# A change to a kernel

A Trainium2 kernel in raw Bass for eight cores. Each change is traced through the code before it is run; then its result is given, and at the end why.

## The inputs

From the reference program:

~~~python
D_MODEL = 2048
BATCH = 1
SEQ = 256
DEPTH = 1
CHUNK = 64
N_META = 16
MIX_DIM = D_MODEL
MLA_HEADS = 8
D_NOPE = 128
D_ROPE = 64
D_QK = D_NOPE + D_ROPE
D_V = 128
Q_RANK = 384
KV_RANK = 512
ROPE_THETA = 10000.0
ATTN_DIM = MLA_HEADS * D_V
Q_BLOCK = 128
CONV_DIM = MIX_DIM - ATTN_DIM
CONV_WIDTH = 3
IN_DIM = Q_RANK + KV_RANK + D_ROPE + 3 * CONV_DIM
PEER_HEADS = 8
N_KEYS = 128
N_EXPERTS = N_KEYS * N_KEYS
D_KEY = 256
D_HALF = D_KEY // 2
PEER_TOPK = 16
PEER_BLOCK = 128
DEEPNORM_ALPHA = (2.0 * DEPTH) ** 0.25
DEEPNORM_BETA = (8.0 * DEPTH) ** -0.25
EPS = 1e-5
NEG_INF = -1e30
kernel_name = "hybrid_mla_shortconv_peer_deepnorm"
_drawn_inputs = setup_inputs
def setup_inputs(seed: int = 0) -> dict:
    key = jax.random.key(seed)
    ks = jax.random.split(key, 24)
    f32 = jnp.float32
    def nrm(k, shape, scale):
        return jax.random.normal(k, shape, f32) * scale
    def gain(k, shape):
        return 1.0 + 0.02 * jax.random.normal(k, shape, f32)
    return {
        "x": nrm(ks[0], (BATCH, SEQ, D_MODEL), 1.0),
        "meta_tokens": nrm(ks[1], (N_META, D_MODEL), 1.0),
        "ln0_g": gain(ks[2], (D_MODEL,)),
        "ln0_b": nrm(ks[3], (D_MODEL,), 0.02),
        "w_in": nrm(ks[4], (DEPTH, D_MODEL, IN_DIM), D_MODEL ** -0.5),
        "q_norm_g": gain(ks[5], (DEPTH, Q_RANK)),
        "kv_norm_g": gain(ks[6], (DEPTH, KV_RANK)),
        "w_uq": nrm(ks[7], (DEPTH, Q_RANK, MLA_HEADS * D_QK), Q_RANK ** -0.5),
        "w_ukv": nrm(ks[8], (DEPTH, KV_RANK, MLA_HEADS * (D_NOPE + D_V)), KV_RANK ** -0.5),
        "conv_w": nrm(ks[9], (DEPTH, CONV_WIDTH, CONV_DIM), CONV_WIDTH ** -0.5),
        "attn_out_g": gain(ks[10], (DEPTH, ATTN_DIM)),
        "conv_out_g": gain(ks[11], (DEPTH, CONV_DIM)),
        "w_o": nrm(ks[12], (DEPTH, MIX_DIM, D_MODEL), MIX_DIM ** -0.5 * DEEPNORM_BETA),
        "ln1_g": gain(ks[13], (DEPTH, D_MODEL)),
        "ln1_b": nrm(ks[14], (DEPTH, D_MODEL), 0.02),
        "peer_w_query": nrm(ks[15], (DEPTH, D_MODEL, PEER_HEADS * D_KEY), D_MODEL ** -0.5),
        "peer_sub_keys": nrm(ks[16], (DEPTH, 2, N_KEYS, D_HALF), D_HALF ** -0.5),
        "peer_u": nrm(ks[17], (DEPTH, N_EXPERTS, D_MODEL), D_MODEL ** -0.5),
        "peer_v": nrm(ks[18], (DEPTH, N_EXPERTS, D_MODEL), DEEPNORM_BETA),
        "ln2_g": gain(ks[19], (DEPTH, D_MODEL)),
        "ln2_b": nrm(ks[20], (DEPTH, D_MODEL), 0.02),
    }
def setup_inputs(seed=0):
    import zlib
    import numpy as np
    out = dict(_drawn_inputs(seed))
    spreads = {}
    factors = {}
    for name, (base, spread) in spreads.items():
        noise = np.random.default_rng([zlib.crc32(name.encode()), seed]).standard_normal(out[name].shape)
        drawn = base * np.exp(spread * noise) if base else spread * noise
        out[name] = __import__('jax').numpy.asarray(drawn.astype(out[name].dtype))
    for name, factor in factors.items():
        out[name] = (out[name] * factor).astype(out[name].dtype)
    return out
~~~

## The kernel

This version passes the check below. Parts that the changes do not touch are left out, as marked.

~~~python
from contextlib import ExitStack
import numpy as np
import concourse.bass as bass
from concourse import mybir
ALU = mybir.AluOpType
ACT = mybir.ActivationFunctionType
AX = mybir.AxisListType
F32 = mybir.dt.float32
U32 = mybir.dt.uint32
I32 = mybir.dt.int32
P = 128
CORES = 8
D = 2048
KT = D // P
SEQ, META = 256, 16
L = META + SEQ
T = SEQ // CORES
J = P // T
W = D // J
PREV = 2
# ... lines 21 to 23 left out
Q_RANK, KV_RANK = 384, 512
QT, KVT = Q_RANK // P, KV_RANK // P
HPG = HEADS // J
# ... lines 27 to 34 left out
PEER_HEADS, N_KEYS, D_HALF, TOPK = 8, 128, 128, 16
BATCHES = PEER_HEADS // J
TILES = BATCHES * TOPK
# ... lines 38 to 44 left out
RING = 15
PAIRS = RING // 2
# ... lines 47 to 52 left out
        self.at, self.width = {}, 0
# ... lines 54 to 56 left out
    def cut(self, array, name, parts=P):
        lo, n = self.at[name]
# ... lines 59 to 61 left out
ROWS = Columns(("ln0_g", W), ("ln0_b", W), ("kv_g", KV_RANK), ("q_g", Q_RANK), ("attn_g", HPG * D_V), ("mask", L),
               ("ln1_g", W), ("ln1_b", W), ("ln2_g", W), ("ln2_b", W))
MIDDLE = Columns(("key_cos", 3 * HALF), ("key_sin", 3 * HALF), ("q_cos", HALF), ("q_sin", HALF),
# ... lines 65 to 67 left out
def order_of_tokens(core):
    own = META + core * T
    first = list(range(own - PREV, own + T))
# ... lines 71 to 79 left out
    for t, (lo, n) in enumerate(KEY_TILES):
# ... lines 81 to 90 left out
X_ORDER = (2, 0, 1)
STREAM = ([("x", t) for t in X_ORDER]
          + [item for i in range(KT // 2) for item in (("ch", 2 * i), ("ch", 2 * i + 1), ("kvq", i))]
          + [("uq", k) for k in range(QT)] + [("b", k) for k in range(KT // 2)] + [("uk", k) for k in range(2)]
# ... lines 95 to 110 stand in the diff
    def sb(name, shape, dt=F32):
        return ctx.enter_context(nc.sbuf_tensor(name, shape, dt))
    def sem(name):
        return ctx.enter_context(nc.semaphore(name))
    with ctx:
        ring = sb("ring", [P, RING, D])
        early, middle = sb("early", [P, EARLY.width]), sb("middle", [P, MIDDLE.width])
        rows_sb = sb("rows_sb", [P, ROWS.width])
        hT = sb("hT", [P, KT * L])
        own_h = sb("own_h", [P, W])
# ... lines 121 to 125 left out
        ones, eps = sb("ones", [P, P]), sb("eps", [P, 1])
        y, tap = sb("y", [P, CT, T]), sb("tap", [P, CT, T])
        square = sb("square", [P, KV_RANK])
# ... lines 129 to 137 left out
        prob = sb("prob", [P, HPG * L])
# ... lines 139 to 146 left out
        bhl, bhlf = sb("bhl", [P, 2, TOPK], U32), sb("bhlf", [P, 2, TOPK])
        key = sb("key", [P, 2, TILES])
        row_f, rows, late_rows = sb("row_f", [P, TILES]), sb("rows", [P, TILES], U32), sb("late_rows", [P, 6], U32)
        gate, gsum = sb("gate", [P, TILES]), sb("gsum", [P, 4])
        dot, acted = sb("dot", [P, TILES, 2]), sb("acted", [P, TILES, 2])
        count_i, count = sb("count_i", [P, N_KEYS + TILES], I32), sb("count", [P, N_KEYS + TILES])
        id_sum, gate_sum, partner = sb("id_sum", [P, TILES]), sb("gate_sum", [P, TILES]), sb("partner", [P, TILES])
        lower, higher, paired = sb("lower", [P, TILES]), sb("higher", [P, TILES]), sb("paired", [P, TILES])
        skipped, keep, owned = sb("skipped", [P, TILES]), sb("keep", [P, TILES]), sb("owned", [P, TILES])
        partner_i, partner_token = sb("partner_i", [P, TILES], U32), sb("partner_token", [P, TILES])
        def reuse(buffer, *shapes):
            lo = 0
            for shape in shapes:
                n, names = int(np.prod(shape)), "abc"[:len(shape)]
                yield buffer[:, lo:lo + n].rearrange(f"p ({' '.join(names)}) -> p {' '.join(names)}",
                                                     **dict(zip(names, shape)))
                lo += n
            assert lo <= buffer.shape[1]
        resid, h1, h1_alpha, spread, mixing, sc, sc2, pqT, cand = reuse(
# ... lines 166 to 177 stand in the diff
        usb, = reuse(prob, (W,))
        meta_part, q_part = reuse(qp, (KV_RANK,), (Q_RANK + D_ROPE,))
        avT, = reuse(qp, (KVT, HPG * P))
        qp, = reuse(qp, (HPG, KV_RANK))
        pT, = reuse(pT, (2, HPG * P))
        prob, = reuse(prob, (HPG, L))
        hT = hT[:, :].rearrange("p (k n) -> p k n", k=KT)
        ckvT = ckvT[:, :].rearrange("p (m n) -> p m n", m=KVT)
# ... lines 186 to 192 stand in the diff
        landed = [sem(f"landed{s}") for s in range(RING)]
        gathered = [sem(f"gathered{s}") for s in range(PAIRS)]
        late_u_landed = [sem(f"late_u{g}_landed") for g in LATE]
# ... lines 196 to 198 left out
        used = {kind: sem(f"{kind}_used") for kind in ("ch", "kvq", "uq", "b", "uk", "uv", "wo", "pq", "u", "v")}
        vec_step = sem("vec_step")
# ... lines 201 to 225 left out
        pq_copied, pq_turned, pqT_copied, keyed, sc_copied = (sem("pq_copied"), sem("pq_turned"), sem("pqT_copied"),
                                                              sem("keyed"), sem("sc_copied"))
        best_shifted, gate_exped, rows_ready, gated = (sem("best_shifted"), sem("gate_exped"), sem("rows_ready"),
                                                       sem("gated"))
# ... lines 230 to 243 stand in the diff
            return ring[:, lo:lo + 2, :].rearrange("p s n -> p (s n)")
        def slot(kind, k, width=D):
# ... lines 246 to 259 stand in the diff
        def wait_gathered(eng, g):
            eng.wait_ge(gathered[g % PAIRS], 16 * (g // PAIRS + 1))
        def wait_slot_free(eng, n):
            if n >= RING:
                kind, k = STREAM[n - RING]
                if kind == "x":
                    eng.wait_ge(hT_odd, KT // 2)
                else:
                    eng.wait_ge(used[kind], k + 1)
        def wait_pair_free(eng, g):
            if g >= PAIRS:
                eng.wait_ge(used["v"], g - PAIRS + 1)
            else:
                latest = max(n for n in range(N_LOADS) if n % RING in (2 * g, 2 * g + 1))
                kind, k = STREAM[latest]
                eng.wait_ge(used[kind], k + 1)
        spread_banks = (0, 1, 2, 4, 5, 6, 7, 0, 1)
        assert len(spread_banks) == len(SPREADS)
        def ch_part(k, which, g):
# ... lines 279 to 290 stand in the diff
            for n in range(N_LOADS):
                kind, k = STREAM[n]
                wait_slot_free(sp, n)
                if kind == "x":
                    lo, rows_n = KEY_TILES[k]
                    sp.dma_start(ring[0:rows_n, n % RING, :], x_all[lo:lo + rows_n, :]).then_inc(landed[n % RING], 16)
                    if k == X_ORDER[-1]:
                        sp.dma_start(middle[:, :], middle_in[:, :]).then_inc(middle_loaded, 16)
                else:
                    src = weights[kind][k]
                    sp.dma_start(ring[:, n % RING, 0:src.shape[1]], src).then_inc(landed[n % RING], 16)
# ... lines 302 to 304 left out
        @block.gpsimd
        def _(pool):
            pool.wait_ge(early_loaded, 16)
# ... lines 308 to 364 stand in the diff
            gather(slot("v", LATE[1])[:, 0:D // 2], 4, late_rows[:, 3:4], last_v_landed[0])
# ... lines 366 to 374 stand in the diff
            def rows_of(j, n=T):
                return slice(j * n, (j + 1) * n)
            def fold_stats(bank, count, width):
# ... lines 378 to 380 left out
            def spread_rows(n):
                lo, w = SPREADS[n]
                if spread_banks[n] in spread_banks[:n]:
                    pe.wait_ge(rows_copied, spread_banks.index(spread_banks[n]) + 1)
# ... lines 385 to 601 left out
            def query(n):
                wait_landed(pe, "pq", n)
                batch, i = n // (KT // 2), n % (KT // 2)
                w = slot("pq", n).rearrange("p (k j n) -> p k j n", k=2, j=J)
                for kk in range(2):
                    k = 2 * i + kk
                    for j in range(J):
                        last = mm(ps[batch][rows_of(j), 0:2 * D_HALF], h1T[:, k % J, (k // J) * T:(k // J + 1) * T],
                                  w[:, kk, j], start=k == 0, stop=k == KT - 1)
                last.then_inc(used["pq"], 1)
            def turn_query(batch):
                pe.wait_ge(pq_copied, batch + 1)
                if batch:
                    pe.wait_ge(sc_copied, batch)
                for c in range(2):
                    last = nc.tensor.transpose(ps[3][:, c * P:(c + 1) * P], pq[:, c * D_HALF:(c + 1) * D_HALF], ident)
                last.then_inc(pq_turned, 1)
            def score_keys(batch):
                pe.wait_ge(pqT_copied, batch + 1)
                sub = MIDDLE.cut(middle, "sub_keys")
                for c in range(2):
                    last = mm(ps[3][:, (2 + c) * P:(3 + c) * P], pqT[:, c, :], sub[:, c * N_KEYS:(c + 1) * N_KEYS],
                              start=True, stop=True)
                last.then_inc(keyed, 1)
# ... lines 626 to 630 left out
            query(KT // 2)
            score_keys(0)
            pe.wait_ge(spread_ready, 1)
# ... lines 634 to 701 stand in the diff
                    pe.wait_ge(next_to_last_v_landed, 16)
                else:
                    wait_gathered(pe, g)
                for j in range(J):
                    mm(out_most[rows_of(j), :], mixing[:, g, :], v_part(g, j, 0, 3), start=False, stop=False)
# ... lines 707 to 714 stand in the diff
            g = TILES - 1
            pe.wait_ge(mixing_ready, g + 1)
            pe.wait_ge(last_v_landed[0], 16)
# ... lines 718 to 726 left out
            last.then_inc(used["v"], 1)
            fold_stats(3, 2, J * 2 * BN)
        @block.scalar
        def _(act):
            act.dma_start(early[:, :], early_in[:, :]).then_inc(early_loaded, 16)
            act.dma_start(row_chunks[:, :], rows_in[:, :]).then_inc(rows_loaded, 16)
            def copy_rows(n):
                lo, w = SPREADS[n]
                act.wait_ge(rows_spread, n + 1)
                nc.scalar.copy(rows_sb[:, lo:lo + w], ps[spread_banks[n]][:, 0:w]).then_inc(rows_copied, 1)
# ... lines 737 to 743 left out
            for n, (t, copies) in enumerate(zip(X_ORDER, (range(0, 5), range(5, 7), range(7, 9)))):
                deviation(n + 1, t, KEY_TILES[t][1])
                if t == 0:
                    act.wait_ge(ln0_scaled, 1)
                    nc.scalar.activation(slot("x", 0), slot("x", 0), ACT.Identity, scale=ln0_scale[:, 0, 0:1],
                                         bias=ln0_scale[:, 0, 1:2]).then_inc(x_normed_act, 1)
# ... lines 750 to 753 left out
            for k in range(0, KT, 2):
                act.wait_ge(h_turned, k + 1)
                nc.scalar.activation(hT[:, k, :], ps[4 + k % 4][:, 0:L], ACT.Identity, scale=g0[:, k:k + 1],
                                     bias=b0[:, k:k + 1]).then_inc(hT_even, 1)
            def mean_square(src, dim, col, done, parts=P):
                nc.scalar.activation(square[0:parts, 0:src.shape[-1]], src, ACT.Square, scale=float(dim) ** -0.5,
                                     accum_out=mean_sq[0:parts, col:col + 1]).then_inc(done, 1)
# ... lines 761 to 789 left out
            for i in range(HPG):
                act.wait_ge(shifted, i + 1)
                nc.scalar.activation(prob[:, i, :], prob[:, i, :], ACT.Exp, bias=smx[:, i, 1:2], scale=SCALE,
                                     accum_out=smx[:, i, 2:3]).then_inc(exped, 1)
# ... lines 794 to 805 left out
            nc.scalar.copy(h1T[:, 0:2, :], ps[2][:, 0:2 * P].rearrange("p (m n) -> p m n", m=2)).then_inc(h1T_act, 1)
            def queries(batch):
                act.wait_ge(used["pq"], (batch + 1) * KT // 2)
                if batch:
                    act.wait_ge(pq_turned, batch)
                nc.scalar.copy(pq[:, :], ps[batch][:, 0:2 * D_HALF]).then_inc(pq_copied, 1)
                act.wait_ge(pq_turned, batch + 1)
                if batch:
                    act.wait_ge(keyed, batch)
                nc.scalar.copy(pqT, ps[3][:, 0:2 * P].rearrange("p (c n) -> p c n", c=2)
                               ).then_inc(pqT_copied, 1)
            def softmax_gate(batch):
                act.wait_ge(best_shifted, batch + 1)
                nc.scalar.activation(gate[:, batch * TOPK:(batch + 1) * TOPK], best[:, :], ACT.Exp, bias=gsum[:, 0:1], scale=1.0,
                                     accum_out=gsum[:, 1:2]).then_inc(gate_exped, 1)
            queries(0)
            act.wait_ge(h1_spread, 1)
            for j in range(J):
                nc.scalar.copy(h1_rows[:, j * 512:(j + 1) * 512], ps[4 + j][:, :]).then_inc(h1_copied, 1)
            softmax_gate(0)
            queries(1)
# ... lines 827 to 854 stand in the diff
            act.wait_ge(out_ready, 2)
            act.dma_start(out[:, W // 2:], resid[:, W // 2:]).then_inc(stored, 16)
        @block.vector
        def _(dve):
            steps = [0]
            def step(ins):
                steps[0] += 1
                ins.then_inc(vec_step, 1)
            def settle():
                dve.wait_ge(vec_step, steps[0])
            def link(ins):
                step(ins)
                settle()
# ... lines 868 to 1046 left out
            def pick(batch):
# ... lines 1048 to 1054 left out
                grid = [P, TOPK, TOPK]
# ... lines 1056 to 1059 left out
                if batch:
                    dve.wait_ge(gated, batch)
                top16(best[:, :], bi[:, :], cand, cand2)
                settle()
                nc.vector.tensor_scalar(gsum[:, 0:1], best[:, 0:1], -1.0, None, ALU.mult).then_inc(best_shifted, 1)
# ... lines 1065 to 1067 left out
                iota = MIDDLE.cut(middle, "iota").unsqueeze(1)
                pairs = [P, 2 * TOPK, TOPK]
                link(nc.vector.tensor_tensor(hot[:, :, :, :].rearrange("p c k n -> p (c k) n"), iota.to_broadcast(pairs),
                                             bhlf[:, :, :].rearrange("p c k -> p (c k)").unsqueeze(2).to_broadcast(pairs),
                                             ALU.is_equal))
                for c in range(2):
                    step(nc.vector.tensor_tensor(hot[:, c], hot[:, c], tif[:, c, :].unsqueeze(1).to_broadcast(grid),
# ... lines 1075 to 1087 stand in the diff
                shape = [P, TOPK, T]
# ... lines 1089 to 1152 stand in the diff
            step(ts(late_rows[:, 2:3], row_f[:, LATE[0]:LATE[1]], 2.0, 1.0, ALU.mult, ALU.add))
            step(ts(late_rows[:, 3:4], row_f[:, LATE[1]:TILES], 4.0, 2.0, ALU.mult, ALU.add))
            for h in range(2):
                step(ts(late_rows[:, 4 + h:5 + h], row_f[:, LATE[1]:TILES], 8.0, float(6 + h), ALU.mult, ALU.add))
# ... lines 1157 to 1177 stand in the diff
            link(nc.vector.bn_stats(own_stats[:, BN:2 * BN], out_rest))
            spread_own(2 * BN)
            block_norm(resid, out_rows, ROWS.cut(rows_sb, "ln2_g"), ROWS.cut(rows_sb, "ln2_b"), 3, 2, out_ready, 2 * BN,
                       pieces=2)
# ... lines 1182 to 1193 left out
        for c, (lo, w) in enumerate(SPREADS):
# ... lines 1195 to 1217 left out
    shared.update(peer_uv=np.concatenate([a["peer_u"][0], quarters_first], axis=1))
    positions = np.concatenate([a["meta_tokens"], a["x"][0]], axis=0)
    maps = []
    for core in range(CORES):
# ... lines 1222 to 1236 left out
    return np.concatenate(parts, axis=0)[None]
~~~

## The check

Each version is built for the chip and then run in the instruction-level simulator with its race detector on. The run must end, and the outputs must be finite and agree with the reference within bounds. A version can fail by a data race, a semaphore race, a deadlock, NaN or inf, wrong values, a read of memory that it has not written, or a refusal by the build. The simulator fills memory that was never written with NaN and refuses most reads of bytes that still belong to an earlier tile.

## Change 1, to the kernel above

~~~diff
--- before.py
+++ after.py
@@ -95,16 +95,14 @@
           + [("uv", k) for k in range(2)] + [("wo", k) for k in range(KT)] + [("pq", k) for k in range(KT)])
 N_LOADS = len(STREAM)
 LATE = (TILES - 2, TILES - 1)
-OWNERS = tuple(range(2, LATE[0] - 1, 2))
-KEPT = PAIRS
-OTHERS = tuple(g for g in range(KEPT, TILES) if g not in OWNERS)
-ENTRIES = tuple(sorted(OWNERS + OTHERS))
-RANK = {g: n for n, g in enumerate(OWNERS + OTHERS)}
+KEPT, FIRST_OWNER, LAST_OWNER, PERIOD = 10, 8, 27, 3
+ENTRIES = tuple(range(FIRST_OWNER, TILES))
+OWNERS = tuple(g for g in ENTRIES if g <= LAST_OWNER and (g - FIRST_OWNER) % PERIOD < PERIOD - 1)
 N_ENTRIES, N_OWNERS = len(ENTRIES), len(OWNERS)
-FIRST_BATCH = sum(g < TOPK for g in ENTRIES)
-KEPT_OWNERS = sum(g < KEPT for g in OWNERS)
+KEPT_OWNERS = KEPT - FIRST_OWNER
+FIRST_BATCH = TOPK - FIRST_OWNER
+UNSKIPPED_DOTS = 4
 ID0 = 8192.0
-GROUPS = N_ENTRIES // 4
 PLACE = {item: n for n, item in enumerate(STREAM)}
 def build(nc, x_all, early_in, rows_in, middle_in, weights, peer_uv, out):
     ctx = ExitStack()
@@ -166,12 +164,13 @@
             hT, (W,), (W,), (W,), (J, P), (TILES, T), (2, N_KEYS), (2, N_KEYS), (2, P), (TOPK * TOPK,))
         hot, cand2, pq = reuse(ckvT, (2, TOPK, TOPK), (TOPK * TOPK,), (2 * D_HALF,))
         h1T, gate_rows = reuse(qpT, (J, P), (N_OWNERS, T))
-        token_rows, = reuse(own_h, (N_OWNERS, T))
-        key2, = reuse(prob, (2, 2 * N_KEYS))
+        key_distance, = reuse(own_h, (4, N_KEYS))
+        key2_places = ([prob[:, n * 2 * N_KEYS:(n + 1) * 2 * N_KEYS] for n in range(2)]
+                       + [square[:, n * 2 * N_KEYS:(n + 1) * 2 * N_KEYS] for n in range(2)])
         table = tap[:, :, :].rearrange("p c t -> p (c t)")
         h1_rows = rows_sb[:, 0:D]
         key1T_places = ([ckv[:, t, :] for t in range(3)] + [qp[:, n * 512:(n + 1) * 512] for n in range(2)]
-                        + [rows_sb[:, D + n * 512:D + (n + 1) * 512] for n in range(2)])
+                        + [rows_sb[:, D:D + 512]])
         iota, mine = count[:, 0:N_KEYS], count[:, N_KEYS:N_KEYS + TILES]
         row_chunks, row_blocks = square[0:ROW_PARTS, :], ckv[0:ROW_PARTS, :, :].rearrange("p t n -> p (t n)")
         csb, = reuse(pT, (W,))
@@ -186,7 +185,7 @@
         qpT = qpT[:, :].rearrange("p (m n) -> p m n", m=KVT)
         psum = ctx.enter_context(nc.psum_tensor("psum", [P, 8 * 512], F32))
         ps = [psum[:, b * 512:(b + 1) * 512] for b in range(8)]
-        spread_rows_psum = psum[:, 4 * 512:8 * 512]
+        partner_h1 = psum[:, 4 * 512:8 * 512]
         out_rows = psum[:, QUARTER_W:QUARTER_W + W]
         out_most, out_rest = out_rows[:, 0:MOST_W], out_rows[:, MOST_W:W]
         ident, same_token = EARLY.cut(early, "ident"), EARLY.cut(early, "same_token")
@@ -230,14 +229,13 @@
         gelu_done, mixing_ready = sem("gelu_done"), sem("mixing_ready")
         most_done = sem("most_done")
         counted, count_ready, h1_copied = sem("counted"), sem("count_ready"), sem("h1_copied")
-        keys_ready, key1_made = sem("keys_ready"), sem("key1_made")
-        key2_made = {batch: sem(f"key2_made{batch}") for batch in range(BATCHES)}
+        keys_ready, key_distant, key2_made = sem("keys_ready"), sem("key_distant"), sem("key2_made")
+        key1_made = {batch: sem(f"key1_made{batch}") for batch in range(BATCHES)}
         tabled, key1_turned, key1T_copied = sem("tabled"), sem("key1_turned"), sem("key1T_copied")
         table_copied, looked_up, lookup_read = sem("table_copied"), sem("looked_up"), sem("lookup_read")
         token_rows_ready, token_rows_turned = sem("token_rows_ready"), sem("token_rows_turned")
-        token_rowsT_copied, gate_rows_ready = sem("token_rowsT_copied"), sem("gate_rows_ready")
-        partner_h1_ready, partner_weighed = sem("partner_h1_ready"), sem("partner_weighed")
-        mixing_joined = sem("mixing_joined")
+        token_rowsT_copied, mixing_joined = sem("token_rowsT_copied"), sem("mixing_joined")
+        partner_h1_ready = sem("partner_h1_ready")
         out_ready, stored = sem("out_ready"), sem("stored")
         def pair(g):
             lo = 2 * (g % PAIRS)
@@ -246,14 +244,15 @@
             if kind in ("u", "v"):
                 return pair(k)[:, 0:D] if kind == "u" else pair(k)[:, D:2 * D]
             return ring[:, PLACE[kind, k] % RING, 0:width]
-        first_pass_out = ring[:, RING - 1, :]
+        spare_slot = ring[:, RING - 1, :]
+        token_rows = spare_slot[:, 0:N_OWNERS * P].rearrange("p (i n) -> p i n", i=N_OWNERS)
         def key1(n):
-            if n < FIRST_BATCH:
-                return square[:, (n % 4) * N_KEYS:(n % 4 + 1) * N_KEYS]
-            return first_pass_out[:, (n - FIRST_BATCH) * N_KEYS:(n - FIRST_BATCH + 1) * N_KEYS]
+            at = (n - FIRST_BATCH) % TOPK
+            return spare_slot[:, at * N_KEYS:(at + 1) * N_KEYS]
         def key1T(n):
             return key1T_places[n // 4][:, (n % 4) * P:(n % 4 + 1) * P]
-        token_rowsT = key1T_places[0]
+        def token_rowsT(i):
+            return key1T_places[i // 4][:, (i % 4) * P:(i % 4 + 1) * P]
         def wait_landed(eng, kind, k):
             n = PLACE[kind, k]
             eng.wait_ge(landed[n % RING], 16 * (n // RING + 1))
@@ -279,12 +278,6 @@
             return slot("ch", k).rearrange("p (w g n) -> p w g n", w=2, g=2)[:, which, g]
         def kvq_part(k, lo, n):
             return slot("kvq", k // 2, 2 * KV_W).rearrange("p (k n) -> p k n", k=2)[:, k % 2, lo:lo + n]
-        def make_key2(engine, n):
-            g = ENTRIES[n]
-            for c, weight in enumerate((mine, gate)):
-                engine.tensor_scalar(key2[:, n % 2, c * N_KEYS:(c + 1) * N_KEYS], iota, key[:, 1, g:g + 1],
-                                     weight[:, g:g + 1], ALU.is_equal, ALU.mult
-                                     ).then_inc(key2_made[g // TOPK], 1)
         block = ctx.enter_context(nc.Block())
         @block.sync
         def _(sp):
@@ -308,57 +301,31 @@
             nc.gpsimd.tensor_copy(row_blocks[:, 0:ROW_PARTS * T].rearrange("p (c t) -> p c t", t=T),
                                   ident[0:ROW_PARTS, 0:ROW_PARTS].unsqueeze(2).to_broadcast([ROW_PARTS, ROW_PARTS, T])
                                   ).then_inc(blocks_made, 1)
-            def number(lo, tiles, step, first):
-                nc.gpsimd.iota(count_i[:, N_KEYS + lo:N_KEYS + lo + step * (tiles - 1) + 1:step], [[P, tiles]],
-                               base=int(ID0) + P * first, channel_multiplier=1).then_inc(counted, 1)
+            def number(tiles, first):
+                lo, step, n = N_KEYS + tiles[0], tiles[1] - tiles[0], len(tiles)
+                nc.gpsimd.iota(count_i[:, lo:lo + step * (n - 1) + 1:step], [[P, n]], base=int(ID0) + P * first,
+                               channel_multiplier=1).then_inc(counted, 1)
             nc.gpsimd.iota(count_i[:, :], [[1, N_KEYS + TILES]], base=0, channel_multiplier=0).then_inc(counted, 1)
             pool.wait_ge(counted, 1)
-            number(OWNERS[0], N_OWNERS, 2, 0)
-            number(OTHERS[0], len(OTHERS) - 2, 2, N_OWNERS)
-            number(LATE[0], 2, 1, N_ENTRIES - 2)
-            pool.wait_ge(counted, 4)
+            number(OWNERS[0:2], 0)
+            number(OWNERS[2::2], 2)
+            number(OWNERS[3::2], 2 + len(OWNERS[2::2]))
+            number(tuple(range(FIRST_OWNER + 2, LAST_OWNER + 2, PERIOD)), N_OWNERS)
+            number(tuple(range(LAST_OWNER + 2, TILES)), N_ENTRIES - (TILES - LAST_OWNER - 2))
+            pool.wait_ge(counted, 6)
             nc.gpsimd.tensor_copy(count[:, :], count_i[:, :]).then_inc(count_ready, 1)
             def gather(o, pieces, index, done):
-                table = peer_uv.rearrange("e (h n) -> (e h) n", h=pieces) if pieces > 1 else peer_uv[:, :]
-                pool.indirect_dma_start(o, None, table, bass.IndirectOffsetOnAxis(ap=index, axis=0),
+                source = peer_uv.rearrange("e (h n) -> (e h) n", h=pieces) if pieces > 1 else peer_uv[:, :]
+                pool.indirect_dma_start(o, None, source, bass.IndirectOffsetOnAxis(ap=index, axis=0),
                                         bounds_check=pieces * N_KEYS * N_KEYS - 1, oob_is_err=False).then_inc(done, 16)
-            def gather_pair(g):
+            for g in range(LATE[0]):
+                if g == 0:
+                    pool.wait_ge(rows_ready, 1)
+                elif g == KEPT:
+                    pool.wait_ge(rows_ready, 2)
                 wait_pair_free(pool, g)
                 gather(pair(g), 1, rows[:, g:g + 1], gathered[g % PAIRS])
-            pool.wait_ge(rows_ready, 1)
-            for g in range(KEPT):
-                gather_pair(g)
-            def make_key1(n):
-                g = ENTRIES[n]
-                nc.gpsimd.tensor_scalar(key1(n), iota, key[:, 0, g:g + 1], None, ALU.is_equal).then_inc(key1_made, 1)
-            pool.wait_ge(count_ready, 1)
-            pool.wait_ge(gated, 1)
-            for n in range(FIRST_BATCH):
-                if n >= 4:
-                    pool.wait_ge(key1_turned, n - 3)
-                make_key1(n)
-                if n >= 2:
-                    pool.wait_ge(tabled, n - 1)
-                make_key2(nc.gpsimd, n)
-            latest = max(n for n in range(N_LOADS) if n % RING == RING - 1)
-            pool.wait_ge(used[STREAM[latest][0]], STREAM[latest][1] + 1)
-            pool.wait_ge(keys_ready, 2)
-            for n in range(FIRST_BATCH, N_ENTRIES):
-                make_key1(n)
-            def join_mixing(g):
-                i = OWNERS.index(g)
-                pool.wait_ge(mixing_ready, g + 1)
-                pool.wait_ge(partner_weighed, i + 1)
-                nc.gpsimd.tensor_tensor(mixing[:, g, :], mixing[:, g, :], gate_rows[:, i, :], ALU.add
-                                        ).then_inc(mixing_joined, 1)
-            pool.wait_ge(rows_ready, 2)
-            for g in range(KEPT, LATE[0]):
-                if g - PAIRS in OWNERS:
-                    join_mixing(g - PAIRS)
-                gather_pair(g)
             for i, g in enumerate(LATE):
-                if g - PAIRS in OWNERS:
-                    join_mixing(g - PAIRS)
                 wait_pair_free(pool, g)
                 gather(slot("u", g), 2, late_rows[:, i:i + 1], late_u_landed[i])
             gather(slot("v", LATE[0]), 2, late_rows[:, 2:3], next_to_last_v_landed)
@@ -366,9 +333,6 @@
             for h in range(2):
                 lo = (2 + h) * D // 4
                 gather(slot("v", LATE[1])[:, lo:lo + D // 4], 8, late_rows[:, 4 + h:5 + h], last_v_landed[1 + h])
-            for g in OWNERS:
-                if g > LATE[1] - PAIRS:
-                    join_mixing(g)
         @block.tensor
         def _(pe):
             mm = nc.tensor.matmul
@@ -634,68 +598,72 @@
             for j in range(J):
                 last = mm(ps[4 + j][:, :], spread[:, j, :], h1, start=True, stop=True)
             last.then_inc(h1_spread, 1)
-            for n in range(KT // 2 + 1, KT):
-                query(n)
-            turn_query(1)
-            score_keys(1)
             def add_to_table(n):
-                pe.wait_ge(key1_made, n + 1)
                 batch = ENTRIES[n] // TOPK
-                pe.wait_ge(key2_made[batch], 2 * (n + 1 - batch * FIRST_BATCH))
-                mm(ps[2][:, 0:2 * N_KEYS], key1(n), key2[:, n % 2, :], start=n == 0, stop=n == N_ENTRIES - 1
+                pe.wait_ge(key1_made[batch], n + 1 - batch * FIRST_BATCH)
+                pe.wait_ge(key2_made, 2 * (n + 1))
+                mm(ps[2][:, 0:2 * N_KEYS], key1(n), key2_places[n % 4], start=n == 0, stop=n == N_ENTRIES - 1
                    ).then_inc(tabled, 1)
-            def turn_key1(n):
                 group = n // 4
-                if n % 4 == 0 and group >= 3:
-                    pe.wait_ge(key1T_copied, group - 2)
-                nc.tensor.transpose(ps[4 + group % 3][:, (n % 4) * P:(n % 4 + 1) * P], key1(n), ident
+                if n % 4 == 0 and group >= 4:
+                    pe.wait_ge(key1T_copied, group - 3)
+                nc.tensor.transpose(ps[4 + group % 4][:, (n % 4) * P:(n % 4 + 1) * P], key1(n), ident
                                     ).then_inc(key1_turned, 1)
             def look_up(n):
                 pe.wait_ge(key1T_copied, n // 4 + 1)
                 if n >= 2:
                     pe.wait_ge(lookup_read, n - 1)
                 width = 2 * N_KEYS if ENTRIES[n] in OWNERS else N_KEYS
-                mm(ps[(3, 7)[n % 2]][:, 0:width], key1T(n), table[:, 0:width], start=True, stop=True
+                mm(ps[2 + n % 2][:, 0:width], key1T(n), table[:, 0:width], start=True, stop=True
                    ).then_inc(looked_up, 1)
+            for n in range(KT // 2 + 1, KT - 1):
+                query(n)
             pe.wait_ge(h1_copied, J)
-            for n in range(FIRST_BATCH):
+            for n in range(FIRST_BATCH // 2):
                 add_to_table(n)
-                turn_key1(n)
-            for n in range(FIRST_BATCH, N_ENTRIES):
+            query(KT - 1)
+            turn_query(1)
+            score_keys(1)
+            for n in range(FIRST_BATCH // 2, N_ENTRIES):
                 add_to_table(n)
-            pe.wait_ge(table_copied, 1)
-            pe.wait_ge(sc_copied, 2)
-            for n in range(FIRST_BATCH):
-                look_up(n)
-            for n in range(FIRST_BATCH, N_ENTRIES):
-                turn_key1(n)
-            for n in range(FIRST_BATCH, N_ENTRIES):
-                look_up(n)
             mm(out_most, ident, h1_alpha[:, 0:MOST_W], start=True, stop=False)
             mm(out_rest, ident, h1_alpha[:, MOST_W:W], start=True, stop=False)
             def v_part(g, j, lo, n):
                 return slot("v", g).rearrange("p (q j n) -> p j q n", q=4, j=J)[:, j, lo:lo + n]
             def turn_token_rows():
-                pe.wait_ge(token_rows_ready, 1)
-                for i in range(0, N_OWNERS, J):
-                    n = min(J, N_OWNERS - i)
-                    last = nc.tensor.transpose(ps[3][0:n * T, i // J * P:(i // J + 1) * P],
-                                               token_rows[:, i:i + n, :].rearrange("p i t -> p (i t)"), ident)
-                last.then_inc(token_rows_turned, 1)
-                pe.wait_ge(token_rowsT_copied, 1)
+                pe.wait_ge(token_rows_ready, 2)
+                for i in range(N_OWNERS):
+                    group = i // 4
+                    if i % 4 == 0 and group >= 2:
+                        pe.wait_ge(token_rowsT_copied, group - 1)
+                    nc.tensor.transpose(ps[2 + group % 2][:, (i % 4) * P:(i % 4 + 1) * P], token_rows[:, i, :], ident
+                                        ).then_inc(token_rows_turned, 1)
             def spread_partner_h1(i):
                 if i:
                     pe.wait_ge(used["u"], OWNERS[i - 1] + 1)
+                else:
+                    pe.wait_ge(token_rowsT_copied, -(-N_OWNERS // 4))
                 for j in range(J):
-                    last = mm(ps[4 + j][:, :], token_rowsT[rows_of(i % J), i // J * P:(i // J + 1) * P],
-                              h1_rows[rows_of(i % J), j * 512:(j + 1) * 512], start=True, stop=True)
+                    last = mm(ps[4 + j][:, :], token_rowsT(i)[rows_of(j), :], h1_rows[rows_of(j), j * 512:(j + 1) * 512],
+                              start=True, stop=True)
                 last.then_inc(partner_h1_ready, 1)
             for g in range(TILES - 1):
-                if g == OWNERS[0]:
+                if g == UNSKIPPED_DOTS - 1:
+                    pe.wait_ge(table_copied, 1)
+                    pe.wait_ge(sc_copied, 2)
+                    look_up(0)
+                    look_up(1)
+                elif g == UNSKIPPED_DOTS:
+                    for n in range(2, N_ENTRIES):
+                        look_up(n)
                     turn_token_rows()
+                elif g == OWNERS[0] - 1:
                     spread_partner_h1(0)
                 if g in OWNERS:
-                    pe.wait_ge(mixing_joined, OWNERS.index(g) + 1)
+                    i = OWNERS.index(g)
+                    if i + 1 < N_OWNERS:
+                        spread_partner_h1(i + 1)
+                    pe.wait_ge(mixing_joined, i + 1)
                 else:
                     pe.wait_ge(mixing_ready, g + 1)
                 if g in LATE:
@@ -707,8 +675,6 @@
                 for j in range(J):
                     last = mm(out_rest[rows_of(j), :], mixing[:, g, :], v_part(g, j, 3, 1), start=False, stop=False)
                 last.then_inc(used["v"], 1)
-                if g in OWNERS[:-1]:
-                    spread_partner_h1(OWNERS.index(g) + 1)
                 if g == LATE[0] - 1:
                     for n in range(WARM_MATMULS):
                         mm(ps[2][:, 0:W // 2], ident, h1_alpha[:, 0:W // 2], start=True, stop=True)
@@ -827,28 +793,35 @@
             softmax_gate(1)
             def copy_key1T(group):
                 act.wait_ge(key1_turned, 4 * (group + 1))
-                nc.scalar.copy(key1T_places[group], ps[4 + group % 3][:, :]).then_inc(key1T_copied, 1)
+                nc.scalar.copy(key1T_places[group], ps[4 + group % 4][:, :]).then_inc(key1T_copied, 1)
             for group in range(FIRST_BATCH // 4):
+                copy_key1T(group)
+            act.wait_ge(keys_ready, 2)
+            act.wait_ge(count_ready, 1)
+            for n in range(FIRST_BATCH, N_ENTRIES):
+                g, i = ENTRIES[n], n - FIRST_BATCH
+                nc.scalar.activation(key_distance[:, i % 2, :], iota, ACT.Abs, scale=-1.0, bias=key[:, 0, g:g + 1]
+                                     ).then_inc(key_distant, 1)
+                act.wait_ge(key_distant, i + 1)
+                nc.scalar.activation(key1(n), key_distance[:, i % 2, :], ACT.Relu, scale=-1.0, bias=ones[:, 0:1]
+                                     ).then_inc(key1_made[1], 1)
+            for group in range(FIRST_BATCH // 4, N_ENTRIES // 4):
                 copy_key1T(group)
             act.wait_ge(tabled, N_ENTRIES)
             nc.scalar.copy(table, ps[2][:, 0:2 * N_KEYS]).then_inc(table_copied, 1)
-            for group in range(FIRST_BATCH // 4, GROUPS):
-                copy_key1T(group)
             for g in range(TILES):
-                if g == OWNERS[0]:
-                    act.wait_ge(token_rows_turned, 1)
-                    nc.scalar.copy(token_rowsT, ps[3][:, :]).then_inc(token_rowsT_copied, 1)
+                if g == UNSKIPPED_DOTS:
+                    for group in range(-(-N_OWNERS // 4)):
+                        n = min(4, N_OWNERS - 4 * group)
+                        act.wait_ge(token_rows_turned, 4 * group + n)
+                        nc.scalar.copy(key1T_places[group][:, 0:n * P], ps[2 + group % 2][:, 0:n * P]
+                                       ).then_inc(token_rowsT_copied, 1)
                 act.wait_ge(used["u"], g + 1)
                 n = 2 if g in OWNERS else 1
                 nc.scalar.activation(acted[:, g, 0:n], dot[:, g, 0:n], ACT.Gelu).then_inc(gelu_done, 1)
                 act.wait_ge(gelu_done, g + 1)
                 if g % TOPK == 0:
                     act.wait_ge(gated, g // TOPK + 1)
-                if g in OWNERS:
-                    i = OWNERS.index(g)
-                    act.wait_ge(gate_rows_ready, 1)
-                    nc.scalar.activation(gate_rows[:, i, :], gate_rows[:, i, :], ACT.Copy, scale=acted[:, g, 1:2]
-                                         ).then_inc(partner_weighed, 1)
                 nc.scalar.activation(mixing[:, g, :], mixing[:, g, :], ACT.Copy, scale=acted[:, g, 0:1]
                                      ).then_inc(mixing_ready, 1)
             deviation(5, 3)
@@ -1075,13 +1048,12 @@
                                                  ALU.mult))
                 settle()
                 tiles = slice(batch * TOPK, (batch + 1) * TOPK)
-                link(nc.vector.tensor_reduce(key[:, :, tiles], hot[:, :, :, :], AX.X, ALU.add))
-                step(nc.vector.scalar_tensor_tensor(out=row_f[:, tiles], in0=key[:, 0, tiles], scalar=float(N_KEYS),
+                nc.vector.tensor_reduce(key[:, :, tiles], hot[:, :, :, :], AX.X, ALU.add).then_inc(keys_ready, 1)
+                dve.wait_ge(keys_ready, batch + 1)
+                link(nc.vector.scalar_tensor_tensor(out=row_f[:, tiles], in0=key[:, 0, tiles], scalar=float(N_KEYS),
                                                     in1=key[:, 1, tiles], op0=ALU.mult, op1=ALU.add))
-                settle()
                 if batch == 0:
                     nc.vector.tensor_copy(rows[:, 0:KEPT], row_f[:, 0:KEPT]).then_inc(rows_ready, 1)
-                nc.vector.tensor_scalar(gsum[:, 3:4], gsum[:, 0:1], 0.0, None, ALU.mult).then_inc(keys_ready, 1)
                 dve.wait_ge(gate_exped, batch + 1)
                 link(nc.vector.reciprocal(gsum[:, 2:3], gsum[:, 1:2]))
                 link(nc.vector.tensor_scalar(gate[:, tiles], gate[:, tiles], gsum[:, 2:3], None, ALU.mult))
@@ -1089,64 +1061,77 @@
                 nc.vector.tensor_tensor(mixing[:, batch * TOPK:(batch + 1) * TOPK, :],
                                         same_token[:, 0:T].unsqueeze(1).to_broadcast(shape),
                                         gate[:, tiles].unsqueeze(2).to_broadcast(shape), ALU.mult).then_inc(gated, 1)
+            def make_key2(n):
+                g = ENTRIES[n]
+                if n >= 4:
+                    dve.wait_ge(tabled, n - 3)
+                for c, weight in enumerate((mine, gate)):
+                    nc.vector.tensor_scalar(key2_places[n % 4][:, c * N_KEYS:(c + 1) * N_KEYS], iota, key[:, 1, g:g + 1],
+                                            weight[:, g:g + 1], ALU.is_equal, ALU.mult).then_inc(key2_made, 1)
             pick(0)
+            dve.wait_ge(count_ready, 1)
+            for n in range(FIRST_BATCH):
+                g = ENTRIES[n]
+                nc.vector.tensor_scalar(key1(n), iota, key[:, 0, g:g + 1], None, ALU.is_equal
+                                        ).then_inc(key1_made[0], 1)
+                make_key2(n)
             pick(1)
-            dve.wait_ge(count_ready, 1)
             for n in range(FIRST_BATCH, N_ENTRIES):
-                dve.wait_ge(tabled, n - 1)
-                make_key2(nc.vector, n)
-            def wait_u(g):
+                make_key2(n)
+            def weigh(g):
                 if g in LATE:
                     dve.wait_ge(late_u_landed[g - LATE[0]], 16)
                 else:
                     wait_gathered(dve, g)
-            def weigh(g):
-                wait_u(g)
-                last = g not in OWNERS
+                owner = g in OWNERS
                 ins = nc.vector.scalar_tensor_tensor(
-                    out=slot("u", g) if last else first_pass_out, in0=slot("u", g),
+                    out=spare_slot if owner else slot("u", g), in0=slot("u", g),
                     scalar=1.0 if g < KEPT else keep[:, g:g + 1], in1=h1_rows, op0=ALU.mult, op1=ALU.mult,
                     accum_out=dot[:, g, 0:1])
-                if last:
+                if not owner:
                     ins.then_inc(used["u"], 1)
                 else:
                     step(ins)
-                    dve.wait_ge(partner_h1_ready, OWNERS.index(g) + 1)
-                    settle()
-                    nc.vector.scalar_tensor_tensor(
-                        out=slot("u", g), in0=slot("u", g), scalar=1.0, in1=spread_rows_psum, op0=ALU.mult, op1=ALU.mult,
-                        accum_out=dot[:, g, 1:2]).then_inc(used["u"], 1)
+            def weigh_for_partner(g):
+                dve.wait_ge(partner_h1_ready, OWNERS.index(g) + 1)
+                settle()
+                nc.vector.scalar_tensor_tensor(
+                    out=slot("u", g), in0=slot("u", g), scalar=1.0, in1=partner_h1, op0=ALU.mult, op1=ALU.mult,
+                    accum_out=dot[:, g, 1:2]).then_inc(used["u"], 1)
             dve.wait_ge(h1_copied, J)
-            for g in range(OWNERS[0]):
+            for g in range(UNSKIPPED_DOTS):
                 weigh(g)
             link(nc.vector.memset(id_sum[:, :], 0.0))
             for n, g in enumerate(ENTRIES):
                 dve.wait_ge(looked_up, n + 1)
-                found = ps[(3, 7)[n % 2]]
                 sums = ((id_sum, 0), (gate_sum, N_KEYS)) if g in OWNERS else ((id_sum, 0),)
                 for total, lo in sums:
-                    ins = nc.vector.scalar_tensor_tensor(out=cand2[:, 0:N_KEYS], in0=iota, scalar=key[:, 1, g:g + 1],
-                                                         in1=found[:, lo:lo + N_KEYS], op0=ALU.is_equal, op1=ALU.mult,
-                                                         accum_out=total[:, g:g + 1])
+                    ins = nc.vector.scalar_tensor_tensor(out=key_distance[:, 2 * (n % 2) + lo // N_KEYS, :], in0=iota,
+                                                         scalar=key[:, 1, g:g + 1],
+                                                         in1=ps[2 + n % 2][:, lo:lo + N_KEYS], op0=ALU.is_equal,
+                                                         op1=ALU.mult, accum_out=total[:, g:g + 1])
                     if total is sums[-1][0]:
                         ins.then_inc(lookup_read, 1)
-                        dve.wait_ge(lookup_read, n + 1)
                     else:
-                        link(ins)
+                        step(ins)
+                if n:
+                    dve.wait_ge(lookup_read, n)
+            dve.wait_ge(lookup_read, N_ENTRIES)
+            settle()
             tt, stt, ts = nc.vector.tensor_tensor, nc.vector.scalar_tensor_tensor, nc.vector.tensor_scalar
             owned_from, skip_from = ID0 + P * N_OWNERS, ID0 + P * KEPT_OWNERS
             link(tt(partner[:, :], id_sum[:, :], mine, ALU.subtract))
             step(ts(paired[:, :], partner[:, :], ID0, None, ALU.is_ge))
             step(tt(lower[:, :], partner[:, :], mine, ALU.min))
-            link(tt(higher[:, :], partner[:, :], mine, ALU.max))
+            step(tt(higher[:, :], partner[:, :], mine, ALU.max))
+            step(tt(skipped[:, :], partner[:, :], mine, ALU.is_lt))
+            step(tt(owned[:, :], partner[:, :], mine, ALU.is_gt))
+            step(nc.vector.tensor_copy(partner_i[:, :], partner[:, :]))
+            settle()
             link(stt(out=paired[:, :], in0=higher[:, :], scalar=2 * ID0, in1=paired[:, :], op0=ALU.is_lt, op1=ALU.mult))
             link(stt(out=paired[:, :], in0=higher[:, :], scalar=skip_from, in1=paired[:, :], op0=ALU.is_ge, op1=ALU.mult))
             link(stt(out=paired[:, :], in0=lower[:, :], scalar=owned_from, in1=paired[:, :], op0=ALU.is_lt, op1=ALU.mult))
-            step(tt(skipped[:, :], partner[:, :], mine, ALU.is_lt))
-            step(tt(owned[:, :], partner[:, :], mine, ALU.is_gt))
-            settle()
-            step(tt(skipped[:, :], skipped[:, :], paired[:, :], ALU.mult))
-            link(tt(owned[:, :], owned[:, :], paired[:, :], ALU.mult))
+            link(tt(skipped[:, :], skipped[:, :], paired[:, :], ALU.mult))
             link(stt(out=row_f[:, KEPT:], in0=skipped[:, KEPT:], scalar=float(N_KEYS * N_KEYS), in1=row_f[:, KEPT:],
                      op0=ALU.mult, op1=ALU.add))
             step(ts(late_rows[:, 0:2], row_f[:, LATE[0]:TILES], 2.0, None, ALU.mult))
@@ -1157,21 +1142,40 @@
             settle()
             nc.vector.tensor_copy(rows[:, KEPT:], row_f[:, KEPT:]).then_inc(rows_ready, 1)
             step(ts(keep[:, :], skipped[:, :], -1.0, 1.0, ALU.mult, ALU.add))
-            link(nc.vector.tensor_copy(partner_i[:, :], partner[:, :]))
+            step(tt(owned[:, :], owned[:, :], paired[:, :], ALU.mult))
             link(ts(partner_i[:, :], partner_i[:, :], T - 1, None, ALU.bitwise_and))
             link(nc.vector.tensor_copy(partner_token[:, :], partner_i[:, :]))
             link(stt(out=partner_token[:, :], in0=partner_token[:, :], scalar=1.0, in1=owned[:, :], op0=ALU.add,
                      op1=ALU.mult))
-            owners = slice(OWNERS[0], OWNERS[-1] + 1, 2)
-            grid = [P, N_OWNERS, T]
-            tt(token_rows, iota[:, 1:T + 1].unsqueeze(1).to_broadcast(grid),
-               partner_token[:, owners].unsqueeze(2).to_broadcast(grid), ALU.is_equal).then_inc(token_rows_ready, 1)
-            link(tt(gate_sum[:, owners], gate_sum[:, owners], gate[:, owners], ALU.subtract))
-            dve.wait_ge(token_rows_ready, 1)
-            tt(gate_rows, token_rows, gate_sum[:, owners].unsqueeze(2).to_broadcast(grid), ALU.mult
-               ).then_inc(gate_rows_ready, 1)
-            for g in range(OWNERS[0], TILES):
+            half = N_OWNERS // 2
+            def owners(array, c):
+                lo = FIRST_OWNER + c
+                return array[:, lo:lo + PERIOD * (half - 1) + 1:PERIOD]
+            for c in range(2):
+                grid = [P, half, J, T]
+                tt(token_rows[:, c::2, :].rearrange("p m (j t) -> p m j t", j=J),
+                   iota[:, 1:T + 1].unsqueeze(1).unsqueeze(1).to_broadcast(grid),
+                   owners(partner_token, c).unsqueeze(2).unsqueeze(3).to_broadcast(grid), ALU.is_equal
+                   ).then_inc(token_rows_ready, 1)
+                step(tt(owners(gate_sum, c), owners(gate_sum, c), owners(gate, c), ALU.subtract))
+            settle()
+            dve.wait_ge(token_rows_ready, 2)
+            for c in range(2):
+                grid = [P, half, T]
+                step(tt(gate_rows[:, c::2, :], token_rows[:, c::2, 0:T],
+                        owners(gate_sum, c).unsqueeze(2).to_broadcast(grid), ALU.mult))
+            for g in range(UNSKIPPED_DOTS, TILES):
+                if g == OWNERS[0]:
+                    dve.wait_ge(token_rows_turned, N_OWNERS)
+                    settle()
                 weigh(g)
+                if g - 1 in OWNERS:
+                    dve.wait_ge(mixing_ready, g)
+                    stt(out=mixing[:, g - 1, :], in0=gate_rows[:, OWNERS.index(g - 1), :],
+                        scalar=acted[:, g - 1, 1:2], in1=mixing[:, g - 1, :], op0=ALU.mult, op1=ALU.add
+                        ).then_inc(mixing_joined, 1)
+                if g in OWNERS:
+                    weigh_for_partner(g)
             dve.wait_ge(most_done, 1)
             step(nc.vector.bn_stats(own_stats[:, 0:BN], out_most))
             dve.wait_ge(used["v"], TILES)
~~~

### Trace

1. The diff, in order.
 - Constants: `KEPT` = 10, `ENTRIES` = 8..31 (24), `OWNERS` = 8,9,11,12,14,15,17,18,20,21,23,24,26,27 (14), `FIRST_BATCH` = 8, `KEPT_OWNERS` = 2, `UNSKIPPED_DOTS` = 4.
 - Views: `key_distance` in `own_h`, four `key2_places` in `prob`/`square`, six `key1T_places`, `token_rows` and `key1` in ring slot 14.
 - Semaphores: `key1_made` split by batch, one `key2_made`, new `key_distant`.
 - Pool: numbering and gathers remain.
 - PE: the table is built partly before `query(15)`. Lookups use banks 2/3 and key turns use banks 4..7. Partner rows are spread one owner ahead.
 - ACT: makes `key1(8..23)` and copies token rows in four groups.
 - DVE: makes `key1(0..7)`, all `key2`, and the joins.

2. Numbering. `number(OWNERS[0:2], 0)` gives tiles 8,9 ranks 0,1. `OWNERS[2::2]` = 11..26 step 3 gives 2..7, and `OWNERS[3::2]` = 12..27 gives 8..13. `range(10, 29, 3)` gives 14..20, and 29..31 start at 24-3 = 21. Every entry is numbered once, and the last slice ends at 160, the width of `count_i`. Increments are 1+5, matching `counted, 6`. Owners hold ranks below 14. Ranks 2 and above are all tiles >= 10, so `skip_from` = ID0+256 never skips tiles 8 or 9, which are gathered early.

3. View sizes. `prob` is 2*272 = 544 columns, and two `key2` places need 512; `square` has 512. Both slices are taken before `prob, = reuse(...)` reshapes it. Six places serve 24/4 = 6 groups, and the last is `rows_sb[2048:2560]`, clear of `h1_rows`. `token_rows` takes 14*128 = 1792 of 2048.

4. Does slot 14 still receive loads? The stream has 3+24+3+8+2+2+16+16 = 74 items. Those at 14 mod 15 are 14, 29, 44 and 59; item 59 is `pq` 1. DVE writes `key1(0)` after `pick(0)`, which waits `gate_exped`; ACT's `softmax_gate(0)` follows `queries(0)`, which waits `used["pq"]` >= 8. Pairs use slots 0..13 only.

5. `key1` reuse. n=0..7 use places 8..15, n=8..15 use 0..7, and n=16..23 use 8..15 again. ACT first runs `copy_key1T(0)` and `(1)`, waiting `key1_turned` 4 and 8. Each turn follows its table matmul on PE, and the Trainium skill's TensorE page states that matmuls complete in program order. Both reads of places 8..15 are therefore finished.

6. Can the table phase deadlock? DVE's `make_key2(7)` waits `tabled` 4, and PE adds n=0..3 before `query(15)`. These need `h1_copied`, which ACT raises before `softmax_gate(0)`. `queries(1)` on ACT then gets `used["pq"]` 16, and `pick(1)` follows. For n=8, PE needs `key1_made[1]` 1 and `key2_made` 18. ACT gets there with `key1_turned` 8 and `keys_ready` 2. For n=16, group 4 waits `key1T_copied` 1, already given; n=20 needs 2, also given. DVE's n=23 needs `tabled` 20. No cycle.

7. ACT's new instructions. `Abs` of `key - iota`, a wait on `key_distant` i+1, then `Relu(1 - distance)` gives exactly 1 or 0 on integers. The write at i+2 into `key_distance[:, i%2]` follows the wait for Abs i+1, behind Relu i; the PSUM page calls ScalarE's queue strict FIFO. `key` is complete by `keys_ready` 2, and `iota` by `count_ready`.

8. Banks. Bank 2 accumulates the table. `look_up(0)` overwrites it only after `table_copied` 1, and bank 3 follows `sc_copied` 2. Look-up n waits `lookup_read` n-1, so its bank was read at n-2. DVE's two reads at an owner go in order, the second incrementing. DVE's scratch place recurs at n+2, after the wait for n's increment. `settle()` plus `lookup_read` 24 precede the use of the sums.

9. Does the main loop stall at g=3 or 4? DVE weighs 0..3 before the lookups, so ACT gives `mixing_ready` 4 without them. PE issues look-ups 0,1 at g=3, and the rest plus the token turns at g=4. DVE raises `token_rows_ready` twice before weighing 4. ACT at g=4 takes groups of 4,4,4,2, waiting 4,8,12,14. PE's group 2 waits `token_rowsT_copied` 1, group 3 waits 2. Pool's g=7..9 need `used["v"]` 1..3, independent of `rows_ready` 2; g=10 needs 4. This closes.

10. Token row shapes. Each output is `[P,7,4,32]`, and the owner slice 8+c step 3 has seven columns, matching `c::2`. That is three free dimensions per operand, and the VectorE scalar page names the tensor-tensor layout as three 3-D patterns. The printed `tensor_reduce` reads `hot` with the same rank, though that is a different layout. This is the least directly supported build point, but no printed rule rejects it.

11. Partner spreading. `token_rowsT(i)[rows_of(j), :]` and `h1_rows[rows_of(j), ...]` share 32 partitions. The token block is repeated over j. The earlier code selected rows by `i % J`, so `h1_rows` repeats in each quadrant and values are unchanged. Different row tiles write different banks 4+j. For i=1, PE waits `used["u"]` 9, past DVE's read for owner 8.

12. Owner loop. At g=8 DVE waits `token_rows_turned` 14 and settles before overwriting slot 14. `weigh_for_partner(8)` needs `partner_h1_ready` 1, issued at PE g=7, and raises `used["u"]` to 9. PE at 8 issues spread 1, then waits `mixing_joined` 1. DVE at 9 weighs 9, waits `mixing_ready` 9, joins 8, then uses spread 1. A middle case, g=17: the join comes at DVE 18, whose gather needs `used["v"]` 12. Last, 27 joins at 28, whose gather needs 22. PE supplies all of these earlier.

13. Removed waits. Pool's joins and ACT's `partner_weighed` go together. `acted[:, g, 1:2]` is covered by `mixing_ready` >= g+1, and `gate_rows` by the settle at g=8. `keep` is settled before tile 10. Skipped tiles keep finite stale pairs, since tile 10 reuses tile 3's pair, and their dot is multiplied by 0.

14. Weighing. The riskiest new access is the shared use of slot 14 (keys, token rows, products). It is closed by `copy_key1T` before ACT's rewrite, by `lookup_read` 24 before the token rows, and by `token_rows_turned` 14 before the products. No fault was found in the printed lines; the four-dimensional operand and hidden lines leave some doubt. The forecast is that this version should pass.

Verdict before the run: it passes the check (chance of passing: 82 in 100).

### Result

The version passed the check. It also gave the right result on a Trainium2 chip.

## Why change 1 passed

A near version failed with a data race:

~~~text
RaceCondition: Single-core race (core 0)
WRITE(key_distance) without proper synchronization with prior op WRITE(key_distance) which is DVE instruction #231, but this WRITE is only synchronized with DVE instructions through #230.
[cut]
~~~

From that version to this one:

~~~diff
--- before.py
+++ after.py
@@ -149,5 +149,4 @@
         dot, acted = sb("dot", [P, TILES, 2]), sb("acted", [P, TILES, 2])
         count_i, count = sb("count_i", [P, N_KEYS + TILES], I32), sb("count", [P, N_KEYS + TILES])
-        key_distance = sb("key_distance", [P, 2, N_KEYS])
         id_sum, gate_sum, partner = sb("id_sum", [P, TILES]), sb("gate_sum", [P, TILES]), sb("partner", [P, TILES])
         lower, higher, paired = sb("lower", [P, TILES]), sb("higher", [P, TILES]), sb("paired", [P, TILES])
@@ -166,4 +165,5 @@
         hot, cand2, pq = reuse(ckvT, (2, TOPK, TOPK), (TOPK * TOPK,), (2 * D_HALF,))
         h1T, gate_rows = reuse(qpT, (J, P), (N_OWNERS, T))
+        key_distance, = reuse(own_h, (4, N_KEYS))
         key2_places = ([prob[:, n * 2 * N_KEYS:(n + 1) * 2 * N_KEYS] for n in range(2)]
                        + [square[:, n * 2 * N_KEYS:(n + 1) * 2 * N_KEYS] for n in range(2)])
@@ -1107,5 +1107,5 @@
                 sums = ((id_sum, 0), (gate_sum, N_KEYS)) if g in OWNERS else ((id_sum, 0),)
                 for total, lo in sums:
-                    ins = nc.vector.scalar_tensor_tensor(out=key_distance[:, lo // N_KEYS, :], in0=iota,
+                    ins = nc.vector.scalar_tensor_tensor(out=key_distance[:, 2 * (n % 2) + lo // N_KEYS, :], in0=iota,
                                                          scalar=key[:, 1, g:g + 1],
                                                          in1=ps[2 + n % 2][:, lo:lo + N_KEYS], op0=ALU.is_equal,
~~~

The near version broke at the scratch output of the look-up loop on the Vector engine. Its values are discarded, since only `accum_out` is used, but two writes still need an order.

The wait trails by one entry. After issuing entry n, DVE runs `dve.wait_ge(lookup_read, n)`, which covers entries 0 to n-1. So when entry n is issued, only entries up to n-2 are known to be done.

The passing line writes `key_distance[:, 2 * (n % 2) + lo // N_KEYS, :]`. A place therefore returns at n+2, behind the wait that covers entry n.

The near version wrote `key_distance[:, lo // N_KEYS, :]`, so entries n and n-1 shared place 0. Between entries 0 and 1 stands only `dve.wait_ge(looked_up, n + 1)`, and `look_up(1)` on PE does not wait for `lookup_read`, so nothing there shows that entry 0's writes are done. The message reports a write of `key_distance` against the write of DVE #231, synchronized only through #230. Likely #230 is the linked memset of `id_sum`, #231 is entry 0's first write, and the refused write is entry 1's.

The rule comes from the message: two writes of the Vector engine to the same bytes need a wait or an explicit drain between them. The Trainium skill's VectorE page measures stale reads after writes on one engine, not two writes in a row. The near version on a chip: not run.

The trace in hindsight. The forecast was right. Step 8 decided it: "DVE's scratch place recurs at n+2, after the wait for n's increment". Recounted, the wait at the end of entry n+1 is for n+1 increments, which covers entries 0 to n, so entry n+2 is safe. That is the access on which the near version failed, although step 14 named slot 14 as the riskiest. The pass settles the doubt of step 10: the build takes the operand with three free dimensions. Step 14 noted doubt over hidden lines; the check and the chip run showed no fault from them.

To carry over. When a wait in a loop is moved to trail one trip behind, check that every buffer written in the loop, discarded scratch outputs included, has as many places as trips that can be in flight.
